# A change to a kernel

A Trainium2 kernel in raw Bass. Each change is traced through the code before it is run; then its result is given, and at the end why.

## The inputs

From the reference program:

~~~python
D_MODEL = 1024
BATCH = 1
SEQ = 512
DEPTH = 2
A_GROUPS = 8
A_GROUP_DIM = 64
A_WIDTH = A_GROUPS * A_GROUP_DIM
A_CHUNK = 128
B_HEADS = 8
B_HEAD_DIM = 64
B_WIDTH = B_HEADS * B_HEAD_DIM
B_BRANCHES = ((128, 1), (512, 4), (2048, 16))
B_BLOCK = 128
C_HEADS = 4
C_DK = 128
C_DV = 256
C_GATE_RANK = 16
C_TAU = 16.0
C_CHUNK = 64
D_FF = 2816
CONV_W = 3
EPS = 1e-6
NEG = -1e30
N_EVEN = (DEPTH + 1) // 2
N_ODD = DEPTH // 2
EVEN_IN = 2 * A_WIDTH + 3 * B_WIDTH
ODD_IN = 2 * C_HEADS * C_DK + 2 * C_HEADS * C_DV + C_GATE_RANK
N_HEADS_ATTN = 8
HEAD_DIM = 64
N_KV_GROUPS = 2
HEADS_PER_GROUP = N_HEADS_ATTN // N_KV_GROUPS
D_ATTN = N_HEADS_ATTN * HEAD_DIM
D_KV = N_KV_GROUPS * HEAD_DIM
D_CONV = D_MODEL - D_ATTN
CONV_WIDTH = 3
CMP_BLOCK = 32
CMP_STRIDE = 16
CMP_OVERLAP = CMP_BLOCK // CMP_STRIDE
CMP_HIDDEN = 256
SEL_BLOCK = 64
SEL_RATIO = SEL_BLOCK // CMP_STRIDE
N_SELECT = 16
WINDOW = 512
Q_BLOCK = 128
ROPE_THETA = 500000.0
ROPE_DIM = HEAD_DIM // 4
NEG_INF = -1e30
def setup_inputs(seed=0):
    out = dict(first_inputs(seed))
    for name, value in second_inputs(seed + 1).items():
        if name != "x":
            out[name + "_2"] = value
    return out
def setup_inputs(seed=0):
    import zlib
    import numpy as np
    out = dict(_drawn_inputs(seed))
    spreads = {}
    factors = {'ev_a_ln_b': 8.0,
     'ev_q_g': 5.195,
     'ev_k_g': 4.489,
     'ffn_conv_b': 4.357,
     'cmp_pe_k_2': 8.0,
     'cmp_pe_v_2': 2.941,
     'ffn2_norm_post_2': 2.714}
    for name, (base, spread) in spreads.items():
        noise = np.random.default_rng([zlib.crc32(name.encode()), seed]).standard_normal(out[name].shape)
        drawn = base * np.exp(spread * noise) if base else spread * noise
        out[name] = __import__('jax').numpy.asarray(drawn.astype(out[name].dtype))
    for name, factor in factors.items():
        out[name] = (out[name] * factor).astype(out[name].dtype)
    return out
~~~

## The kernel

This version passes the check below. Parts that the changes do not touch are left out, as marked.

~~~python
from contextlib import ExitStack
import numpy as np
import concourse.bass as bass
from concourse import mybir
F32 = mybir.dt.float32
F32R = mybir.dt.float32r
I32 = mybir.dt.int32
ALU = mybir.AluOpType
ACT = mybir.ActivationFunctionType
AX = mybir.AxisListType
P = 128
T = 512
# ... lines 13 to 15 left out
FT = FF // P
FPAIRS = FT // 2
EPS = 1e-6
NEG = -1e30
CW = 256
HD = 64
CHUNK = KT * CW
RING = 4
# ... lines 24 to 26 left out
TT = T // P
N_NORMS = 10
N_POST = 6
PC = {}
def _columns():
    at = 0
# ... lines 33 to 35 left out
        PC[name] = at
        at += n
    return at
PCOLS = _columns()
# ... lines 40 to 47 left out
class Count:
# ... lines 49 to 53 left out
    def __call__(self, sem, k=1):
# ... lines 55 to 57 left out
    def skip(self, sem, k=1):
        self.n[id(sem)] = self.n.get(id(sem), 0) + k
    def loop(self, eng, trips, body):
        before, marks = dict(self.n), (self.chunk, self.group)
# ... lines 62 to 83 left out
class Core:
    def __init__(self, nc, ctx):
        self.nc = nc
        def at(name, shape, offset, dt=F32, parts=P):
            t = nc.alloc_sbuf_tensor_at(name, [parts, *shape], dt, offset=offset)
            n = -(-int(np.prod(shape)) * 4 // 32) * 32
            return t, offset + n
# ... lines 91 to 96 left out
        MH = o
        self.hid_hi, o = at("hid_hi", [FT, T], MH, F32R)
        ML = o
# ... lines 100 to 102 left out
        self.w_lo, _ = at("w_lo", [RING, KT, CW], RAW, F32R)
        self.w_hi, o = at("w_hi", [RING, KT, CW], o, F32R)
        self.rstd, o = at("rstd", [T], o)
        self.acc, o = at("acc", [2, T], o)
        SC = o
        self.sq, o = at("sq", [2, T], SC)
        VA = o
        self.val, o = at("val", [2, T], VA)
        self.diag, _ = at("diag", [TT, P], o)
        self.gate, o = at("gate", [2, T + 2], o)
        self.par, o = at("par", [PCOLS], o)
        self.ident, o = at("ident", [P], o)
        self.ones, o = at("ones", [P], o)
        self.blockones, o = at("blockones", [P], o)
        self.stat, o = at("stat", [64], o)
        self.col, o = at("col", [8], o)
# ... lines 119 to 121 left out
        self.y, _ = at("y", [KT, T], HH)
        M1, M2 = MH + 8 * T * 4, ML + 8 * T * 4
        self.ev_qk, _ = at("ev_qk", [8, T], M1)
        self.ev_u, _ = at("ev_u", [4, T], M1 + 16384)
        self.ev_mask, _ = at("ev_mask", [T], M1 + 24576)
        self.tri, _ = at("tri", [P], M1 + 26624)
        self.ev_vx, _ = at("ev_vx", [TT, 512], M2)
        self.ev_bs, _ = at("ev_bs", [4, P], M2 + 8192)
        self.ev_vtok, _ = at("ev_vtok", [TT, 512], M2 + 16384)
        self.ev_ws, _ = at("ev_ws", [8, P], M2 + 24576)
        self.ev_mix, _ = at("ev_mix", [4, T], ML + 8192)
        self.ev_p = [at(f"ev_p{i}", [2, T], o)[0] for i, o in enumerate((M2, M2 + 4096, M2 + 10240))]
        self.ev_pT, _ = at("ev_pT", [2, 2, T], HL)
        self.od_q, _ = at("od_q", [4, T], M1)
        self.od_k, _ = at("od_k", [4, T], M1 + 8192)
        self.od_b, _ = at("od_b", [T], M1 + 16384)
        self.od_e1, _ = at("od_e1", [T], M1 + 18432)
        self.od_e2, _ = at("od_e2", [T], M1 + 20480)
        self.od_e3, _ = at("od_e3", [T], M1 + 22528)
        self.od_s0, _ = at("od_s0", [4, CW], M1 + 24576)
        self.od_vtok, _ = at("od_vtok", [TT, 1024], M2)
        self.od_at, _ = at("od_at", [TT, P], M2 + 18432)
        self.od_ga, _ = at("od_ga", [T], M2 + 20480)
        self.od_reset, _ = at("od_reset", [T], M2 + 22528)
        self.od_wa, _ = at("od_wa", [512], M2 + 24576)
        self.od_mask, _ = at("od_mask", [P], M2 + 26624, I32)
        self.od_decays, _ = at("od_decays", [4, 8], M2 + 27648)
        self.od_kstoks, _ = at("od_kstoks", [4, T], ML + 8192)
        self.od_s1, _ = at("od_s1", [3, CW], MH + 12288)
        self.od_t1, _ = at("od_t1", [T], ML)
        self.od_t2, _ = at("od_t2", [T], ML + 2048)
        self.od_r, _ = at("od_r", [8, T], MH)
        self.b_q, _ = at("b_q", [4, T], M1)
        self.b_qr, _ = at("b_qr", [4, T], M1 + 8192)
        self.b_flat, _ = at("b_flat", [1024], M1 + 12288)
# ... lines 157 to 162 stand in the diff
        self.b_k, _ = at("b_k", [2, T], M1 + 24576)
        self.b_cmask0, _ = at("b_cmask0", [TT, 4, 32], M1 + 24576)
        self.b_r, _ = at("b_r", [2, 2, T], M2)
        self.b_a_hi, _ = at("b_a_hi", [2, 16 * 64], M2 + 8192, F32R)
        self.b_a_lo, _ = at("b_a_lo", [2, 16 * 64], M2 + 16384, F32R)
        self.b_p, _ = at("b_p", [3, 2, T], M2)
        self.b_pT, _ = at("b_pT", [2, 2, T], M2 + 12288)
        self.b_oT, _ = at("b_oT", [4, T], M2 + 20480)
        self.b_w2k, _ = at("b_w2k", [2, P], M2 + 24576)
        self.b_w2v, _ = at("b_w2v", [2, HD], M2 + 25600)
        self.b_hT, _ = at("b_hT", [2, 2, 4, 32], M2 + 26112)
        self.b_kc, _ = at("b_kc", [32], M2 + 28160)
# ... lines 175 to 188 stand in the diff
        self.b_cmask, _ = at("b_cmask", [TT, 4, 32], ML + 13312, F32R)
        self.ps = [nc.alloc_psum_tensor(f"main{i}", [P, 2, T], F32) for i in range(2)]
        self.mp = [nc.alloc_psum_tensor(f"misc{i}", [P, 2, T], F32) for i in range(2)]
        self.m = [self.mp[i // 2][:, i % 2, :] for i in range(4)]
        self.score_slot = {}
        self.result_slot = {}
        def sem(name):
            return ctx.enter_context(nc.semaphore(name))
# ... lines 197 to 216 left out
        self.acc_ready = sem("acc_ready")
# ... lines 218 to 274 left out
        self.b_masks_loaded = sem("b_masks_loaded")
# ... lines 276 to 295 left out
        self.half_sq = sem("half_sq")
        self.half_ssq = sem("half_ssq")
# ... lines 298 to 301 left out
        self.masks_turned = sem("masks_turned")
        self.half_spread = sem("half_spread")
        self.half_diag = sem("half_diag")
        self.a_cmp_norm = sem("a_cmp_norm")
        self.a_oT = sem("a_oT")
        self.a_copied = sem("a_copied")
# ... lines 308 to 313 stand in the diff
        self.a_cmp_sub = sem("a_cmp_sub")
        self.a_cmp_exp = sem("a_cmp_exp")
        self.a_gate_exp = sem("a_gate_exp")
        self.a_val = sem("a_val")
        self.diag_ready = sem("diag_ready")
        self.spread_ready = sem("spread_ready")
        self.rstd_copied = sem("rstd_copied")
# ... lines 321 to 341 left out
def chunk_products(pe, n, c, acc, hi, lo, nk, k0=0, start=True, stop=True, wait_k=None, mt=2, at={}):
# ... lines 343 to 360 left out
def token_products(pe, n, c, acc, at={}):
# ... lines 362 to 393 left out
def token_sums(pe, bank, ones, src, start, stop):
    for i in range(TT):
        last = pe.matmul(bank[:, i:i + 1], src[:, i * P:(i + 1) * P], ones[:, 0:1],
                         start=start and i == 0, stop=stop and i == TT - 1)
    return last
def sum_squares(pe, n, c):
    n.skip(c.acc_ready, 5)
    pe.wait_ge(c.acc_ready, n(c.acc_ready))
    token_sums(pe, c.m[0], c.ones, c.acc[:, 0, :], True, True).then_inc(c.ssq_ready, 1)
def spread(pe, n, c):
    for i in range(TT):
        pe.wait_ge(c.diag_ready, n(c.diag_ready))
        last = pe.matmul(c.m[1][:, i * P:(i + 1) * P], c.ones[:, :], c.diag[:, i, :], start=True, stop=True)
    last.then_inc(c.spread_ready, 1)
def norm_hooks(pe, n, c):
    return {1: lambda: sum_squares(pe, n, c), 3: lambda: spread(pe, n, c)}
def first_pair(pe, n, c, accs):
    slots = [n.chunk % RING, (n.chunk + 1) % RING]
# ... lines 412 to 459 left out
    for _ in range(k):
# ... lines 461 to 464 left out
def last_sums(pe, n, c):
    pe.wait_ge(c.p_sqb, n(c.p_sqb, 4))
    token_sums(pe, c.m[0], c.ones, c.sq[:, 1, :], False, True).then_inc(c.ssq_ready, 1)
# ... lines 468 to 472 left out
    chunk_products(pe, n, c, slot_after_extra(pe, n, c), c.h_hi, c.h_lo, KT, at={1: lambda: spread(pe, n, c)})
    chunk_products(pe, n, c, slot_after_extra(pe, n, c), c.h_hi, c.h_lo, KT)
    def pair(e, i):
        for _ in range(2):
# ... lines 477 to 482 left out
        acc = group_slot(pe, n, c)
# ... lines 484 to 492 left out
def out_tensor(pe, n, c):
    def two_groups(e, i):
        for _ in range(2):
            chunk_products(e, n, c, group_slot(e, n, c), c.hid_hi, c.hid_lo, KT)
    chunk_products(pe, n, c, group_slot(pe, n, c), c.hid_hi, c.hid_lo, KT, wait_k=c.hid_lo_done)
# ... lines 498 to 500 left out
def split_next(act, n, c):
    s = n.chunk % RING
    act.wait_ge(c.w_loaded[s], n(c.w_loaded[s], 16))
    act.activation(c.w_hi[:, s, :, :].rearrange("p k n -> p (k n)"), c.stage[:, s, :], ACT.Copy)\
        .then_inc(c.w_hi_done, 1)
    n.chunk += 1
def norm_std(act, n, c):
    act.wait_ge(c.ssq_ready, n(c.ssq_ready))
    act.activation(c.col[:, 0:4], c.m[0][:, 0:4], ACT.Sqrt, bias=c.eps, scale=1.0 / D).then_inc(c.std_ready, 1)
def norm_copy(act, n, c):
    n.skip(c.acc_ready, 2)
    norm_std(act, n, c)
    act.wait_ge(c.spread_ready, n(c.spread_ready))
    act.activation(c.rstd[:, :], c.m[1][:, :], ACT.Copy).then_inc(c.rstd_copied, 1)
def next_h_scalar(act, n, c, m, ready, norm):
    if ready is not None:
        act.wait_ge(ready, n(ready))
    for j in range(2):
        col = PC["norm"] + norm * 8
        act.activation(tile(c.h_hi, 2 * m + j), tile(c.x, 2 * m + j), ACT.Copy,
                       scale=c.par[:, bass.ds(col + 2 * m + j, 1)]).then_inc(c.h_hi_done, 1)
    act.wait_ge(c.acc_ready, n(c.acc_ready))
    carry(act, c, True)
    act.activation(c.sq[:, :, :], two(c.x, m), ACT.Square).then_inc(c.sq_ready, 1)
def ffn_in_scalar(act, n, c, conv):
    def pair(e, i, last=False):
        e.wait_ge(c.gate_ready, n(c.gate_ready))
        if conv is not None:
            for j in range(2):
                f = 2 * i + j
                col = PC["fcw"] + conv * FT * 3
                e.activation(c.sq[:, j, :], c.gate[:, j, 0:T], ACT.Identity,
                             bias=c.par[:, bass.ds(PC["fcb"] + conv * FT + f, 1)],
                             scale=c.par[:, bass.ds(col + f, 1)]).then_inc(c.conv_tap, 1)
            e.wait_ge(c.conv_sum, n(c.conv_sum, 4))
            e.activation(c.sq[:, :, :], c.sq[:, :, :], ACT.Silu).then_inc(c.act_ready, 1)
        else:
            e.activation(c.sq[:, :, :], c.gate[:, :, 2:], ACT.Silu).then_inc(c.act_ready, 1)
# ... lines 539 to 542 left out
        e.activation(two(c.hid_hi, i), c.val[:, :, :], ACT.Copy).then_inc(c.hid_hi_done, 1)
# ... lines 544 to 550 left out
def result_scalar(act, n, c, chunks, norm, post):
# ... lines 552 to 557 left out
    for m in range(4):
        for _ in range(chunks):
            split_next(act, n, c)
        acc = c.ps[(c.result_slot[post] + m) % 2]
        if m < 3:
# ... lines 563 to 566 left out
            act.activation(out[:, 0, :], acc[:, 0, :], ACT.Square).then_inc(c.p_sqa, 1)
            act.wait_ge(c.p_yg, n(c.p_yg))
            act.activation(out[:, 1, :], acc[:, 1, :], ACT.Square).then_inc(c.p_sqb, 1)
        else:
            act.wait_ge(c.bank0_done, n(c.bank0_done))
            act.wait_ge(c.p_add, n(c.p_add))
            act.activation(c.sq[:, 0, :], acc[:, 0, :], ACT.Square).then_inc(c.p_sqa, 1)
            act.activation(c.col[:, 4:5], c.eps, ACT.Sqrt)
            act.wait_ge(c.chunk_done, n.chunk - AHEAD)
            act.activation(c.sq[:, 1, :], acc[:, 1, :], ACT.Square).then_inc(c.p_sqb, 1)
# ... lines 577 to 581 left out
    for k in range(KT):
        act.wait_ge(c.x_ready, n(c.x_ready))
        col = PC["norm"] + norm * 8 + k
        act.activation(c.h_hi[:, k, :], c.x[:, k, :], ACT.Copy, scale=c.par[:, col:col + 1])\
            .then_inc(c.h_hi_done, 1)
        if k == 1:
            act.activation(c.acc[:, :, :], two(c.x, 0), ACT.Square).then_inc(c.sq_ready, 1)
        if k in (3, 5):
            act.activation((c.sq, c.val)[k // 4][:, :, :], two(c.x, k // 2), ACT.Square).then_inc(c.sq_ready, 1)
        if k == 7:
            act.wait_ge(c.acc_ready, n(c.acc_ready, 2))
            act.activation(c.sq[:, :, :], two(c.x, 3), ACT.Square).then_inc(c.sq_ready, 1)
# ... lines 594 to 602 left out
def norm_recip(dve, n, c):
    norm_diag(dve, n, c)
    n.skip(c.spread_ready)
    dve.wait_ge(c.rstd_copied, n(c.rstd_copied))
# ... lines 607 to 624 left out
    col = PC["norm"] + norm * 8
# ... lines 626 to 631 left out
def ffn_in_vector(dve, n, c, conv):
    rstd = over_tiles(c.rstd[:, :])
# ... lines 634 to 683 left out
        col = PC["post"] + post * 8 + 2 * m + b
        return dve.tensor_scalar(c.y[:, 2 * m + b, :], acc[:, b, :], c.par[:, col:col + 1], None, ALU.mult)
    for m in range(4):
        acc = c.ps[n.slot()]
# ... lines 688 to 724 left out
        col = PC["norm"] + norm * 8 + k
# ... lines 726 to 751 left out
def even_tensor(pe, n, c, norm):
# ... lines 753 to 757 left out
    def zv(at={}):
# ... lines 759 to 782 left out
    def scores(s):
# ... lines 784 to 793 left out
        for hh in range(2):
            rows = slice(HD * hh, HD * hh + HD)
# ... lines 796 to 800 left out
        for hh in range(2):
# ... lines 802 to 826 left out
    z(at=norm_hooks(pe, n, c))
# ... lines 828 to 830 left out
    z(at={4: row_sums})
# ... lines 832 to 848 left out
def even_scalar(act, n, c, norm, a, out):
# ... lines 850 to 870 left out
    def centred_squares():
        act.wait_ge(c.xn_ready, 1)
        act.wait_ge(c.head_done, n(c.head_done))
        for t in range(TT):
            last = act.activation(c.sq[:, t % 2, :], c.ev_vx[:, t, :], ACT.Square, bias=c.stat[:, 40 + t:41 + t],
                                  accum_out=c.stat[:, 44 + t:45 + t])
# ... lines 877 to 887 left out
    def exps(s):
        m, i = EV_STEPS[s]
        for hh in range(2):
# ... lines 891 to 893 left out
            act.activation(p, p, ACT.Exp, bias=c.stat[:, u:u + 1], scale=-1.0,
                           accum_out=c.stat[:, 48 + u:49 + u]).then_inc(c.exp_ready, 1)
    def copies(s):
        m, i = EV_STEPS[s]
        for hh in range(2):
# ... lines 899 to 940 left out
def even_vector(dve, n, c, norm):
    rstd = over_tiles(c.rstd[:, :])
# ... lines 943 to 990 left out
        col = PC["lng"] + m
# ... lines 992 to 1007 left out
        for hh in range(2):
# ... lines 1009 to 1018 left out
        for hh in range(2):
# ... lines 1020 to 1072 left out
def odd_tensor(pe, n, c, norm):
# ... lines 1074 to 1108 left out
    def output(h):
        pe.wait_ge(c.attn_masked, h + 1)
        pe.wait_ge(c.state_ready, (N_CH - 1) * (h + 1))
        for k in range(2):
            bank = c.m[1 + k]
# ... lines 1114 to 1123 left out
    def sums(h):
# ... lines 1125 to 1127 left out
        last.then_inc(c.half_ssq, 1)
# ... lines 1129 to 1135 left out
    def zv(at={}):
# ... lines 1137 to 1139 left out
    z(at={**norm_hooks(pe, n, c), 7: lambda: logits(0)})
    z()
    z(at={4: lambda: turn(0), 5: lambda: logits(1)})
# ... lines 1143 to 1145 left out
    z(at={2: lambda: sums(0), 5: lambda: spread_head(0)})
    zv({0: lambda: turn(3), 2: lambda: attn(1), 5: lambda: late_kv(1), 7: lambda: output(1)})
    z(at={2: lambda: sums(1), 5: lambda: spread_head(1)})
    zv({2: lambda: attn(2), 5: lambda: late_kv(2), 7: lambda: output(2)})
    z(at={2: lambda: sums(2), 4: lambda: spread_head(2), 5: lambda: attn(3), 7: lambda: late_kv(3)})
    z(at={1: lambda: output(3), 4: lambda: sums(3), 6: lambda: spread_head(3)})
    out_tensor(pe, n, c)
def odd_scalar(act, n, c, norm, a, out):
# ... lines 1154 to 1156 left out
    def decay(h):
        bias = c.par[:, PC["ba"] + h:PC["ba"] + h + 1]
        act.wait_ge(c.logit_ready, n(c.logit_ready))
        act.activation(c.od_t1[:, :], c.m[3][:, :], ACT.Abs, bias=bias).then_inc(c.abs_ready, 1)
        act.wait_ge(c.abs_ready, n(c.abs_ready))
        act.activation(c.od_t1[:, :], c.od_t1[:, :], ACT.Exp, scale=-1.0).then_inc(c.abs_ready, 1)
        act.wait_ge(c.abs_ready, n(c.abs_ready))
        act.activation(c.od_t1[:, :], c.od_t1[:, :], ACT.Ln, bias=c.one).then_inc(c.ln_ready, 1)
    def exps(h):
        act.wait_ge(c.decay_ready, n(c.decay_ready))
        act.activation(c.od_e1[:, :], c.od_b[:, :], ACT.Exp, scale=1.0 / TAU).then_inc(c.od_exp, 1)
        act.wait_ge(c.left_ready, n(c.left_ready))
        act.activation(c.od_e3[:, :], c.od_e3[:, :], ACT.Exp, scale=1.0 / TAU).then_inc(c.od_exp, 1)
        act.activation(c.od_e2[:, :], c.od_b[:, :], ACT.Exp, scale=-1.0 / TAU).then_inc(c.od_exp, 1)
    def keys(h):
        act.wait_ge(c.ks_turned, n(c.ks_turned))
        act.activation(c.od_kstoks[:, h, :], c.m[3][:, :], ACT.Copy).then_inc(c.kstok_ready, 1)
    def squares(h):
        act.wait_ge(c.o_copied, n(c.o_copied))
        act.activation(c.sq[:, :, :], head_out(c, h)[:, :, :], ACT.Square).then_inc(c.head_sq, 1)
    def std(h):
        act.wait_ge(c.half_ssq, n(c.half_ssq))
# ... lines 1179 to 1189 left out
    def high(h):
        act.wait_ge(c.mixed, n(c.mixed))
        act.activation(c.hid_hi[:, 2 * h:2 * h + 2, :], head_out(c, h)[:, :, :], ACT.Copy).then_inc(c.hid_hi_done, 1)
# ... lines 1193 to 1242 left out
def odd_vector(dve, n, c, norm):
# ... lines 1244 to 1256 left out
    def decay(h):
        dve.wait_ge(c.ln_ready, n(c.ln_ready))
        dve.tensor_scalar(c.od_t2[:, :], c.m[3][:, :], c.par[:, PC["ba"] + h:PC["ba"] + h + 1], 0.0,
                          ALU.add, ALU.min).then_inc(c.od_chain, 1)
# ... lines 1261 to 1287 left out
    def states(h, js):
        dve.wait_ge(c.kv_ready, n(c.kv_ready))
        for j in js:
            if j == 0:
                dve.tensor_copy(state(c, 1), kv_cell(c, 0)).then_inc(c.state_ready, 1)
            else:
                dve.wait_ge(c.state_ready, n(c.state_ready))
                dve.scalar_tensor_tensor(state(c, j + 1), state(c, j), c.od_decays[:, h, j:j + 1],
                                         kv_cell(c, j), ALU.mult, ALU.add).then_inc(c.state_ready, 1)
# ... lines 1297 to 1393 left out
STEPS = nsa_steps()
N_STEPS = len(STEPS)
EXPS = [2 * len(brs) for _, _, brs in STEPS]
def exps_until(s):
    return sum(EXPS[:s])
def group_starts(s):
    return s == 0 or STEPS[s][0] != STEPS[s - 1][0]
def group_ends(s):
# ... lines 1402 to 1410 stand in the diff
    def compressed(kv):
        acc = group_slot(pe, n, c)
        pe.wait_ge(c.a_lo_done, n(c.a_lo_done))
        for half in range(2):
# ... lines 1415 to 1448 left out
        for t in range(TT):
            last = pe.transpose(c.m[3][:, t * P:(t + 1) * P], c.b_kv[:, 1, t * P:(t + 1) * P], c.ident[:, :])
        last.then_inc(c.tok_ready, 1)
# ... lines 1452 to 1458 stand in the diff
    def gates_turn():
        pe.wait_ge(c.gates_taken, n(c.gates_taken))
# ... lines 1461 to 1464 left out
    def scores(s):
        i, m, brs = STEPS[s]
        w = (i + 1) * P
        bank = c.ps[(s + c.score_slot[l]) % 2]
# ... lines 1469 to 1484 stand in the diff
        for hh in range(2):
            pe.wait_ge(c.a_norm, 2 * (N_STEPS * l + s) + hh + 1)
            pe.wait_ge(c.a_copied, 50 * l + 2 * s + hh + 1)
            for t in range(len(brs) * (i + 1)):
                last = pe.transpose(c.m[hh][:, t * P:(t + 1) * P], c.b_p[:, s % 3, hh, t * P:(t + 1) * P],
                                    c.ident[:, :])
            last.then_inc(c.a_probT, 1)
    def values(s):
        i, m, brs = STEPS[s]
        pe.wait_ge(c.a_copied, 50 * l + 2 * s + 4)
        for r, br in enumerate(brs):
            for j in range(i + 1):
                t = r * (i + 1) + j
                for hh in range(2):
                    last = pe.matmul(c.m[2 + i % 2][HD * hh:HD * hh + HD, m * P:(m + 1) * P],
                                     c.b_va[:, br, j, hh, :], c.b_pT[:, s % 2, hh, t * P:(t + 1) * P],
                                     start=False, stop=group_ends(s) and r == len(brs) - 1 and j == i)
        if group_ends(s):
# ... lines 1503 to 1509 stand in the diff
                    rows = slice(HD * hh, HD * hh + HD)
                    pe.matmul(c.mp[1][:, hh, i * P + m * 32:i * P + (m + 1) * 32],
                              c.b_q[rows, m, i * P:(i + 1) * P], c.b_kc[rows, :],
                              start=i == 0 and m == 0, stop=False)
        for hh in range(2):
# ... lines 1515 to 1517 left out
    def compressed_prob_turn():
        pe.wait_ge(c.a_cmp_norm, l + 1)
        for hh in range(2):
# ... lines 1521 to 1523 left out
            last.then_inc(c.a_probT, 1)
    def compressed_values(i):
# ... lines 1526 to 1529 left out
        if i < 2:
            pe.wait_ge(c.a_oT, 4 * l + 2 - i)
        for m in range(4):
            for hh in range(2):
# ... lines 1534 to 1543 stand in the diff
            last = pe.matmul(c.m[2][:, i * P:(i + 1) * P], c.ones[:, :], c.diag[:, i, :], start=True, stop=True)
        last.then_inc(c.half_spread, 1)
    first_pair(pe, n, c, [group_slot(pe, n, c), extra_slot(n, c)])
    chunk_products(pe, n, c, slot_after_extra(pe, n, c), c.h_hi, c.h_lo, KT, at={1: lambda: spread(pe, n, c)})
# ... lines 1548 to 1568 left out
    z()
    rope_was_read()
    gates_turn()
# ... lines 1572 to 1581 stand in the diff
    c.score_slot[l] = n.slot()
# ... lines 1583 to 1591 stand in the diff
        if s >= 3:
            if group_starts(s - 3):
                compressed_values(STEPS[s - 3][0])
            values(s - 3)
    def half(acc, s, k0, start, stop, at={}):
        for k in range(k0, k0 + 4):
            if k in at:
                at[k]()
            for m in range(2):
                w = (c.w_hi[:, s, k, m * P:(m + 1) * P], c.w_lo[:, s, k, m * P:(m + 1) * P])
                r = (c.hid_hi[:, k, :], c.hid_lo[:, k, :])
                for j, (a, b) in enumerate(((1, 0), (0, 1), (0, 0))):
                    last = pe.matmul(acc[:, m, :], w[a], r[b], start=start and k == k0 and j == 0,
# ... lines 1605 to 1614 stand in the diff
            last = pe.matmul(c.m[1][:, i * P:(i + 1) * P], c.ones[:, :], c.diag[:, i, :], start=True, stop=True)
        last.then_inc(c.half_spread, 1)
    c.result_slot[post] = n.slot()
    slots = [n.chunk % RING, (n.chunk + 1) % RING]
# ... lines 1619 to 1627 stand in the diff
        half(accs[j], slots[j], 0, False, True, at=tile_done if j == 0 else {}).then_inc(c.chunk_done, 1)
        n.chunk += 1
    chunk_products(pe, n, c, group_slot(pe, n, c), c.hid_hi, c.hid_lo, KT)
# ... lines 1631 to 1655 stand in the diff
        act.wait_ge(c.tok_ready, n(c.tok_ready))
        act.activation(c.b_va[:, b, :, :, :], c.m[3][:, :].rearrange("p (t g d) -> p t g d", t=TT, g=2),
                       ACT.Copy).then_inc(c.tok_copied, 1)
# ... lines 1659 to 1678 left out
    trig(c.b_cos)
    rounded(0)
    split_next(act, n, c)
# ... lines 1682 to 1694 stand in the diff
        last = act.activation(c.b_kc[r, 0:N_CMP], c.m[3][r, g * N_CMP:(g + 1) * N_CMP], ACT.Copy)
    last.then_inc(c.cmp_copied, 1)
# ... lines 1697 to 1714 stand in the diff
    split_next(act, n, c)
    for hh in range(2):
        act.wait_ge(c.a_probT, 50 * l + hh + 1)
        act.activation(c.b_pcT[:, hh, :], c.m[hh][:, :], ACT.Copy).then_inc(c.a_copied, 1)
    split_next(act, n, c)
    groups = 0
    half_done = n(c.half_done, 2)
    for s in range(N_STEPS + 4):
        if s >= 4 and group_ends(s - 4):
            i = STEPS[s - 4][0]
# ... lines 1725 to 1734 stand in the diff
            w = (i + 1) * P * len(brs)
            for hh in range(2):
                act.wait_ge(c.a_probT, 50 * l + 2 * s - 2 + hh + 1)
                act.activation(c.b_pT[:, (s - 2) % 2, hh, 0:w], c.m[hh][:, 0:w], ACT.Copy).then_inc(c.a_copied, 1)
# ... lines 1739 to 1766 stand in the diff
    act.wait_ge(c.half_ssq, n(c.half_ssq))
    act.activation(c.col[:, 0:4], c.m[0][:, 0:4], ACT.Sqrt, bias=c.eps, scale=1.0 / 512).then_inc(c.half_std, 1)
    for m in range(4):
        act.wait_ge(c.a_val, 4 * l + m + 1)
        act.activation(c.hid_hi[:, m, :], c.b_oT[:, m, :], ACT.Copy).then_inc(c.hid_hi_done, 1)
    n.skip(c.group_taken, 14)
    result_scalar(act, n, c, 1, norm, post)
def nsa_vector(dve, n, c, l, norm, post):
    def take(dst, scale=1.0, extra=False):
# ... lines 1776 to 1783 left out
    def step(ins):
        ins.then_inc(c.nsa_step, 1)
        dve.wait_ge(c.nsa_step, n(c.nsa_step))
# ... lines 1787 to 1796 left out
    def rope_k(b):
# ... lines 1798 to 1800 left out
        dve.tensor_tensor(c.b_ang[:, :], c.m[1][:, :], c.b_sin[:, :], ALU.mult).then_inc(c.rope_read, 1)
        dve.wait_ge(c.rope_read, n(c.rope_read))
        step(dve.tensor_tensor(k, k, c.b_ang[:, :], ALU.add))
# ... lines 1804 to 1810 stand in the diff
        dve.wait_ge(c.rope_read, n(c.rope_read))
        dve.wait_ge(c.nsa_step, n(c.nsa_step))
        q = c.b_qr[:, 2 * j:2 * j + 2, :]
        step(dve.tensor_tensor(q, q, c.val[:, :, :], ALU.add))
# ... lines 1815 to 1842 left out
    def hidden(kv):
        n.skip(c.chunk_done)
        dve.wait_ge(c.chunk_done, n(c.chunk_done))
        dve.tensor_copy(c.b_h[kv][0:BOTH, :], c.ps[n.slot()][0:BOTH, 0, 0:CW]).then_inc(c.group_taken, 1)
# ... lines 1847 to 1901 left out
    step(dve.tensor_reduce(cst, cells, AX.X, ALU.max, negate=True))
# ... lines 1903 to 1907 left out
    rows = c.b_cst[:, :, :].rearrange("p h (i m) -> p h i m", i=TT)
# ... lines 1909 to 1916 left out
    def shares(s):
        i, m, brs = STEPS[s]
        w = (i + 1) * P
        dve.wait_ge(c.a_prob, 64 * l + exps_until(s + 1))
        den = c.b_den[:, s % 4, :].rearrange("p (h b) -> p h b", h=2)[:, :, brs[0]:brs[-1] + 1]
        gate = c.b_g[:, i, 8 + 4 * m:12 + 4 * m].rearrange("p (h b) -> p h b", h=2)[:, :, brs[0]:brs[-1] + 1]
        step(dve.reciprocal(den, den))
# ... lines 1924 to 1960 stand in the diff
                                     c.hid_hi[:, 4 + m, :].bitcast(F32), ALU.mult, ALU.subtract)\
                .then_inc(c.hid_lo_done, 1)
    dve.wait_ge(c.half_std, n(c.half_std))
    step(dve.reciprocal(c.col[:, 0:4], c.col[:, 0:4]))
    for i in range(TT):
        last = dve.tensor_scalar(c.diag[:, i, :], c.ident[:, :], c.col[:, i:i + 1], None, ALU.mult)
# ... lines 1967 to 1979 left out
def build(nc, a, out, plan, n_chunks):
    ctx = ExitStack()
    with ctx:
# ... lines 1983 to 1992 left out
        def _(sp):
            n = Count()
            sp.dma_start(c.par[:, :], a["par"]).then_inc(c.params_loaded, 16)
# ... lines 1996 to 2035 left out
        def _(act):
# ... lines 2037 to 2039 left out
            act.dma_start(c.ones[:, :], a["ones"]).then_inc(c.ones_loaded, 16)
# ... lines 2041 to 2054 left out
def first_scalar(act, n, c, norm, a, out):
    for p in range(PARTS):
        act.wait_ge(c.w_part[p], 16)
        act.activation(c.w_hi[:, 0, 2 * p:2 * p + 2, :].rearrange("p k n -> p (k n)"),
                       c.stage[:, 0, p * PART:(p + 1) * PART], ACT.Copy).then_inc(c.part_hi, 1)
# ... lines 2060 to 2067 left out
    for m, t in enumerate((c.acc, c.sq, c.val, c.sq)):
        if m == 3:
            act.wait_ge(c.acc_ready, n(c.acc_ready, 2))
        act.activation(t[:, :, :], two(c.x, m), ACT.Square).then_inc(c.sq_ready, 1)
# ... lines 2072 to 2074 left out
        col = PC["norm"] + norm * 8 + k
# ... lines 2076 to 2108 left out
        after = 4 + 3 * (l + 1) if l == 0 else None
# ... lines 2110 to 2113 left out
def weight_chunks(w):
    rows, cols = w.shape
# ... lines 2116 to 2153 left out
def parameters(a):
    par = np.zeros((P, PCOLS), np.float32)
# ... lines 2156 to 2179 left out
def constants():
    p = np.arange(P)
    q, k = p[:, None], p[None, :]
    dist = q - np.arange(T)[None, :] + 384
# ... lines 2184 to 2188 left out
    cmask = np.full((P, TT, 4, 32), NEG, np.float32)
# ... lines 2190 to 2196 left out
            turn[h + d, h + d + 8] = 1
    return dict(
        ident=np.eye(P, dtype=np.float32), ones=np.ones((P, P), np.float32),
# ... lines 2200 to 2206 stand in the diff
    from concourse import mybir as _mybir
    from concourse.bass_utils import run_bass_kernel_spmd as _run
    a = {k: np.asarray(v) for k, v in inputs.items()}
# ... lines 2210 to 2229 left out
~~~

## The check

Each version is built for the chip and then run in the instruction-level simulator with its race detector on. The run must end, and the outputs must be finite and agree with the reference within bounds. A version can fail by a data race, a semaphore race, a deadlock, NaN or inf, wrong values, a read of memory that it has not written, or a refusal by the build. The simulator fills memory that was never written with NaN and refuses most reads of bytes that still belong to an earlier tile.

## Change 1, to the kernel above

~~~diff
--- before.py
+++ after.py
@@ -157,6 +157,7 @@
         self.b_u = [at("b_u0", [2, T], M1 + 20480)[0], at("b_u1", [2, T], ML + 8192)[0]]
         self.b_vbd, _ = at("b_vbd", [2, 4, HD], M1 + 16384)
         self.b_pcT, _ = at("b_pcT", [2, T], M1 + 18432)
+        self.b_amask, _ = at("b_amask", [T], M1 + 20480)
         self.b_den, _ = at("b_den", [4, 4], M1 + 24064)
         self.b_nmax, _ = at("b_nmax", [4, 4], M1 + 24128)
         self.b_cst, _ = at("b_cst", [2, 16], M1 + 24192)
@@ -175,14 +176,12 @@
         self.b_va, _ = at("b_va", [2, TT, 2, HD], MH)
         self.b_cos, _ = at("b_cos", [T], MH + 4160)
         self.b_g, _ = at("b_g", [TT, 24], MH + 6208)
-        self.b_mask, _ = at("b_mask", [P], MH + 6592, F32R)
         self.b_identr, _ = at("b_identr", [P], MH + 7104, F32R)
         self.b_valid, _ = at("b_valid", [1], MH + 7616)
         self.b_sin, _ = at("b_sin", [T], MH + 8192)
         self.b_ang, _ = at("b_ang", [T], MH + 10240)
         self.b_pos, _ = at("b_pos", [T], MH + 12288, I32)
         self.b_turn, _ = at("b_turn", [P], MH + 14336)
-        self.b_mask0, _ = at("b_mask0", [P], MH + 14848)
         self.b_y, _ = at("b_y", [4, T], ML)
         self.b_kv, _ = at("b_kv", [2, T], ML + 8192)
         self.b_h = [at("b_h0", [CW], ML + 12288)[0], at("b_h1", [CW], ML + 15360)[0]]
@@ -308,6 +307,7 @@
         self.a_norm = sem("a_norm")
         self.a_score = sem("a_score")
         self.a_max = sem("a_max")
+        self.a_sum = sem("a_sum")
         self.a_prob = sem("a_prob")
         self.a_probT = sem("a_probT")
         self.a_pv = sem("a_pv")
@@ -1402,9 +1402,11 @@
     return s == N_STEPS - 1 or STEPS[s][0] != STEPS[s + 1][0]
 def score_view(c, l, s):
     i, _, brs = STEPS[s]
+    return c.ps[(s + c.score_slot[l]) % 2]
+def step_prob(c, s, hh, r):
+    i, _, brs = STEPS[s]
     w = (i + 1) * P
-    t = c.ps[(s + c.score_slot[l]) % 2][:, :, 0:w * len(brs)]
-    return t if len(brs) == 1 else t.rearrange("p b (r k) -> p b r k", r=2)
+    return c.b_p[:, s % 3, hh, r * w:(r + 1) * w]
 def nsa_tensor(pe, n, c, l, norm, post):
     def z(**kw):
         chunk_products(pe, n, c, group_slot(pe, n, c), c.h_hi, c.h_lo, KT, **kw)
@@ -1452,7 +1454,7 @@
     def turn_q(j):
         pe.wait_ge(c.q_taken, n(c.q_taken))
         for k in range(2):
-            last = pe.matmul(c.m[1 + k][:, :], c.b_turn[:, :], c.b_q[:, 2 * j + k, :], start=True, stop=True)
+            last = pe.matmul(c.m[1 - j + k][:, :], c.b_turn[:, :], c.b_q[:, 2 * j + k, :], start=True, stop=True)
         last.then_inc(c.rope_ps, 1)
     def rope_was_read():
         pe.wait_ge(c.rope_read, n(c.rope_read))
@@ -1469,16 +1471,12 @@
         if s < 2:
             pe.wait_ge(c.group_taken, n.group - 1 + s)
         else:
-            pe.wait_ge(c.a_prob, 64 * l + exps_until(s - 1))
+            pe.wait_ge(c.a_max, 64 * l + exps_until(s - 1))
         for r, br in enumerate(brs):
             for hh in range(2):
                 rows = slice(HD * hh, HD * hh + HD)
-                pe.matmul(bank[:, hh, r * w:(r + 1) * w], c.b_qr[rows, m, i * P:(i + 1) * P],
-                          c.b_k[rows, br, 0:w], start=r == 0, stop=False)
-        for hh in range(2):
-            for r in range(len(brs)):
-                last = pe.matmul(bank[:, hh, r * w + i * P:r * w + (i + 1) * P], c.b_identr[:, :],
-                                 c.b_mask[:, :], start=False, stop=r == len(brs) - 1)
+                last = pe.matmul(bank[:, hh, r * w:(r + 1) * w], c.b_qr[rows, m, i * P:(i + 1) * P],
+                                 c.b_k[rows, br, 0:w], start=True, stop=True)
         last.then_inc(c.a_score, 1)
     def turn(s):
         i, m, brs = STEPS[s]
@@ -1503,7 +1501,7 @@
             last.then_inc(c.a_pv, 1)
     def compressed_scores():
         pe.wait_ge(c.cmp_copied, 2 * l + 1)
-        pe.wait_ge(c.masks_turned, 3 * (l + 1))
+        pe.wait_ge(c.masks_turned, 2 * (l + 1))
         for i in range(TT):
             for m in range(4):
                 for hh in range(2):
@@ -1534,10 +1532,8 @@
                 pe.matmul(c.m[2 + i % 2][HD * hh:HD * hh + HD, m * P:(m + 1) * P], c.b_vbd[:, hh, m, :],
                           c.b_pcT[:, hh, i * P:(i + 1) * P], start=m == 0, stop=False)
     def half_sums():
-        pe.wait_ge(c.half_sq, n(c.half_sq, 2))
-        for k in range(4):
-            last = token_sums(pe, c.m[2], c.ones, (c.sq, c.val)[k // 2][:, k % 2, :], k == 0, k == 3)
-        last.then_inc(c.half_ssq, 1)
+        pe.wait_ge(c.a_sum, 5 * l + 1)
+        token_sums(pe, c.m[2], c.ones, c.acc[:, 0, :], True, True).then_inc(c.half_ssq, 1)
     def half_spread():
         pe.wait_ge(c.half_diag, n(c.half_diag))
         for i in range(TT):
@@ -1572,10 +1568,10 @@
     z()
     pe.wait_ge(c.a_gate_exp, l + 1)
     turn_q(1)
-    rope_was_read()
     pe.wait_ge(c.tok_copied, n(c.tok_copied))
     compressed_scores()
     z()
+    rope_was_read()
     compressed_prob_turn()
     z()
     z()
@@ -1583,9 +1579,9 @@
     for s in range(N_STEPS + 3):
         if s < N_STEPS:
             scores(s)
-        if s == 3:
+        if s == 5:
             half_sums()
-        if s == 6:
+        if s == 8:
             half_spread()
         if 2 <= s < N_STEPS + 2:
             turn(s - 2)
@@ -1605,10 +1601,8 @@
                                      stop=stop and k == k0 + 3 and j == 2)
         return last
     def o_sums():
-        pe.wait_ge(c.a_oT, 4 * l + 4)
-        for k in range(4):
-            last = token_sums(pe, c.m[0], c.ones, (c.sq, c.val)[k // 2][:, k % 2, :], k == 0, k == 3)
-        last.then_inc(c.half_ssq, 1)
+        pe.wait_ge(c.a_sum, 5 * l + 5)
+        token_sums(pe, c.m[0], c.ones, c.acc[:, 1, :], True, True).then_inc(c.half_ssq, 1)
     def o_spread():
         pe.wait_ge(c.half_diag, n(c.half_diag))
         for i in range(TT):
@@ -1619,9 +1613,9 @@
     accs = [group_slot(pe, n, c), group_slot(pe, n, c)]
     pe.wait_ge(c.w_lo_done, n(c.w_lo_done))
     pe.wait_ge(c.hid_lo_done, n(c.hid_lo_done, 4))
-    half(accs[0], slots[0], 4, True, False, at={6: o_sums})
+    half(accs[0], slots[0], 4, True, False, at={7: o_sums})
     pe.wait_ge(c.w_lo_done, n(c.w_lo_done))
-    half(accs[1], slots[1], 4, True, False, at={5: o_spread})
+    half(accs[1], slots[1], 4, True, False, at={6: o_spread})
     first = n(c.hid_lo_done, 4) - 4
     tile_done = {k: (lambda k=k: pe.wait_ge(c.hid_lo_done, first + k + 1)) for k in range(4)}
     for j in range(2):
@@ -1631,25 +1625,27 @@
     chunk_halves(pe, n, c, group_slot(pe, n, c), c.hid_hi, c.hid_lo, KT, 0, True, lambda: first_sums(pe, n, c))
     last_sums(pe, n, c)
 def nsa_scalar(act, n, c, l, norm, post, a, out):
+    split_next(act, n, c)
+    n.skip(c.acc_ready, 2)
+    norm_std(act, n, c)
     act.wait_ge(c.nsa_free, n(c.nsa_free))
     act.dma_start(c.b_pos[:, :], a["pos"]).then_inc(c.pos_loaded, 16)
     act.dma_start(c.b_turn[:, :], a["b_turn"]).then_inc(c.turn_loaded, 16)
-    act.dma_start(c.b_mask0[:, :], a["b_mask"]).then_inc(c.b_masks_loaded, 16)
+    act.wait_ge(c.spread_ready, n(c.spread_ready))
+    act.activation(c.rstd[:, :], c.m[1][:, :], ACT.Copy).then_inc(c.rstd_copied, 1)
+    split_next(act, n, c)
     act.dma_start(c.b_cmask0[:, :, :, :], a["b_cmask"]).then_inc(c.b_masks_loaded, 16)
     act.dma_start(c.b_valid[:, :], a["b_valid"]).then_inc(c.b_masks_loaded, 16)
     act.dma_start(c.b_w2k[:, :, :], a["w2k"][l]).then_inc(c.w2_loaded, 16)
     act.dma_start(c.b_w2v[:, :, :], a["w2v"][l]).then_inc(c.w2_loaded, 16)
-    split_next(act, n, c)
-    split_next(act, n, c)
-    norm_copy(act, n, c)
     act.wait_ge(c.kc_taken, n(c.kc_taken))
     for par in range(2):
         for g in range(2):
             act.dma_start(c.b_r[64 * par:64 * par + 64, :, g, 0:T - par],
                           c.sq[64 * g:64 * g + 64, :, par:T]).then_inc(c.pairs_loaded, 16)
-    act.wait_ge(c.b_masks_loaded, n(c.b_masks_loaded, 48))
+    act.wait_ge(c.b_masks_loaded, n(c.b_masks_loaded, 32))
+    n.skip(c.b_masks_loaded, 16)
     act.activation(c.b_identr[:, :], c.ident[:, :], ACT.Copy).then_inc(c.masks_turned, 1)
-    act.activation(c.b_mask[:, :], c.b_mask0[:, :], ACT.Copy).then_inc(c.masks_turned, 1)
     act.activation(c.b_cmask[:, :, :, :], c.b_cmask0[:, :, :, :], ACT.Copy)\
         .then_inc(c.masks_turned, 1)
     def token_values(b):
@@ -1682,13 +1678,14 @@
     rounded(1)
     token_values(0)
     split_next(act, n, c)
+    split_next(act, n, c)
     gelu(0)
+    act.dma_start(c.b_amask[:, :], a["b_amask"]).then_inc(c.b_masks_loaded, 16)
     split_next(act, n, c)
     trig(c.b_sin)
     split_next(act, n, c)
     act.wait_ge(c.zeros_ready, l + 1)
     turned_h()
-    split_next(act, n, c)
     act.wait_ge(c.cmp_out, n(c.cmp_out))
     for g in range(2):
         r = slice(HD * g, HD * g + HD)
@@ -1697,18 +1694,17 @@
     gelu(1)
     split_next(act, n, c)
     turned_h()
-    split_next(act, n, c)
     act.wait_ge(c.cmp_out, n(c.cmp_out))
     for m in range(4):
         r = slice(32 * m, 32 * m + 32)
         last = act.activation(c.b_vbd[r, :, m, :], c.m[3][r, 0:P].rearrange("p (g d) -> p g d", g=2), ACT.Copy)
     last.then_inc(c.cmp_copied, 1)
+    split_next(act, n, c)
     token_values(1)
     split_next(act, n, c)
     act.wait_ge(c.gates_turned, n(c.gates_turned))
     act.activation(c.b_g[:, :, :].rearrange("p t h -> p (t h)"), c.m[1][:, 0:TT * 24], ACT.Exp, scale=-1.0)\
         .then_inc(c.a_gate_exp, 1)
-    split_next(act, n, c)
     split_next(act, n, c)
     act.wait_ge(c.a_cmp_sub, l + 1)
     act.activation(c.b_p[:, 2, :, :], c.b_p[:, 2, :, :], ACT.Exp).then_inc(c.a_cmp_exp, 1)
@@ -1725,10 +1721,9 @@
             bank = c.m[2 + i % 2][:, :].rearrange("p (m q) -> p m q", m=4)
             act.wait_ge(c.a_pv, 4 * l + groups + 1)
             act.activation(c.b_oT[:, :, i * P:(i + 1) * P], bank, ACT.Copy)
-            for j in range(2):
-                last = act.activation((c.sq, c.val)[j][:, :, i * P:(i + 1) * P], bank[:, 2 * j:2 * j + 2, :],
-                                      ACT.Square)
-            last.then_inc(c.a_oT, 1)
+            if groups >= 1:
+                act.wait_ge(c.a_sum, 5 * l + 1 + groups)
+            act.activation(c.sq[:, 0, :].rearrange("p (m q) -> p m q", m=4), bank, ACT.Square).then_inc(c.a_oT, 1)
             groups += 1
         if 2 <= s < N_STEPS + 2:
             i, m, brs = STEPS[s - 2]
@@ -1739,28 +1734,27 @@
         if s < N_STEPS:
             i, m, brs = STEPS[s]
             w = (i + 1) * P
-            act.wait_ge(c.a_max, N_STEPS * l + s + 1)
             for hh in range(2):
                 for r, br in enumerate(brs):
-                    u = hh * len(brs) + r
-                    act.activation(c.b_p[:, s % 3, hh, r * w:(r + 1) * w],
-                                   c.ps[(s + c.score_slot[l]) % 2][:, hh, r * w:(r + 1) * w],
-                                   ACT.Exp, bias=c.b_nmax[:, s % 4, u:u + 1],
-                                   accum_out=c.b_den[:, s % 4, 2 * hh + br:2 * hh + br + 1]).then_inc(c.a_prob, 1)
+                    u = 2 * hh + br
+                    act.wait_ge(c.a_max, 64 * l + exps_until(s) + hh * len(brs) + r + 1)
+                    act.activation(step_prob(c, s, hh, r), step_prob(c, s, hh, r), ACT.Exp, scale=-1.0,
+                                   bias=c.b_nmax[:, s % 4, u:u + 1],
+                                   accum_out=c.b_den[:, s % 4, u:u + 1]).then_inc(c.a_prob, 1)
         if s == 2:
             act.wait_ge(c.conv_done, n(c.conv_done))
             for j in range(2):
                 act.activation((c.sq, c.val)[j][:, :, :], c.b_y[:, 2 * j:2 * j + 2, :], ACT.Square)\
                     .then_inc(c.half_sq, 1)
-        if s == 4:
+        if s == 6:
             act.wait_ge(c.half_ssq, n(c.half_ssq))
             act.activation(c.col[:, 0:4], c.m[2][:, 0:4], ACT.Sqrt, bias=c.eps, scale=1.0 / 512)\
                 .then_inc(c.half_std, 1)
-        if 9 <= s < 13:
-            if s == 9:
+        if 11 <= s < 15:
+            if s == 11:
                 act.wait_ge(c.half_done, half_done)
-            col = PC["con"] + 4 * l + s - 9
-            act.activation(c.hid_hi[:, s - 5, :], c.b_y[:, s - 9, :], ACT.Copy, scale=c.par[:, col:col + 1])\
+            col = PC["con"] + 4 * l + s - 11
+            act.activation(c.hid_hi[:, s - 7, :], c.b_y[:, s - 11, :], ACT.Copy, scale=c.par[:, col:col + 1])\
                 .then_inc(c.hid_hi_done, 1)
         if s == N_STEPS:
             act.activation(c.col[:, 4:5], c.eps, ACT.Sqrt)
@@ -1804,7 +1798,7 @@
     def rope_q(j):
         dve.wait_ge(c.rope_ps, n(c.rope_ps))
         for k in range(2):
-            last = dve.tensor_tensor(c.b_qr[:, 2 * j + k, :], c.m[1 + k][:, :], c.b_sin[:, :], ALU.mult)
+            last = dve.tensor_tensor(c.b_qr[:, 2 * j + k, :], c.m[1 - j + k][:, :], c.b_sin[:, :], ALU.mult)
         last.then_inc(c.rope_read, 1)
         dve.tensor_tensor(c.val[:, :, :], c.b_q[:, 2 * j:2 * j + 2, :], over_tiles(c.b_cos[:, :]), ALU.mult)\
             .then_inc(c.nsa_step, 1)
@@ -1924,37 +1918,56 @@
         step(dve.tensor_tensor(den, den, gate, ALU.mult))
         for hh in range(2):
             for r, br in enumerate(brs):
-                p = c.b_p[:, s % 3, hh, r * w:(r + 1) * w]
+                p = step_prob(c, s, hh, r)
                 u = 2 * hh + br
                 last = dve.tensor_scalar(p, p, c.b_den[:, s % 4, u:u + 1], None, ALU.mult)
             last.then_inc(c.a_norm, 1)
-    for s in range(N_STEPS + 1):
+    def group_sums(s):
+        g = 3 - STEPS[s][0]
+        i = STEPS[s][0]
+        dve.wait_ge(c.a_oT, 4 * l + g + 1)
+        dve.tensor_reduce(c.acc[:, 1, i * P:(i + 1) * P], c.sq[:, 0, :].rearrange("p (m q) -> p q m", m=4), AX.X,
+                          ALU.add).then_inc(c.a_sum, 1)
+    for s in range(N_STEPS + 5):
         if s < N_STEPS:
-            k = len(STEPS[s][2])
-            out = c.b_nmax[:, s % 4, 0:2 * k]
+            i, _, brs = STEPS[s]
+            w = (i + 1) * P
             dve.wait_ge(c.a_score, 25 * l + s + 2)
-            dve.tensor_reduce(out if k == 1 else out.rearrange("p (b r) -> p b r", b=2), score_view(c, l, s),
-                              AX.X, ALU.max, negate=True).then_inc(c.a_max, 1)
+            if s == 0:
+                dve.wait_ge(c.b_masks_loaded, 48 * (l + 1))
+            if s >= 2:
+                dve.wait_ge(c.a_probT, 50 * l + 2 * s - 2)
+            for hh in range(2):
+                for r, br in enumerate(brs):
+                    dve.tensor_tensor_reduce(step_prob(c, s, hh, r), score_view(c, l, s)[:, hh, r * w:(r + 1) * w],
+                                             c.b_amask[:, T - w:T], -1.0, 3e38, ALU.add, ALU.min,
+                                             c.b_nmax[:, s % 4, 2 * hh + br:2 * hh + br + 1]).then_inc(c.a_max, 1)
         if s == 0:
             gated(1)
             signal(c.conv_done)
-        if s >= 1:
+        if 1 <= s <= N_STEPS:
             shares(s - 1)
-        if s == 5:
+        if s == 4:
+            dve.wait_ge(c.half_sq, n(c.half_sq, 2))
+            step(dve.tensor_tensor(c.sq[:, :, :], c.sq[:, :, :], c.val[:, :, :], ALU.add))
+            dve.tensor_tensor(c.acc[:, 0, :], c.sq[:, 0, :], c.sq[:, 1, :], ALU.add).then_inc(c.a_sum, 1)
+        if s >= 5 and s - 5 < N_STEPS and group_ends(s - 5):
+            group_sums(s - 5)
+        if s == 7:
             dve.wait_ge(c.half_std, n(c.half_std))
             step(dve.reciprocal(c.col[:, 0:4], c.col[:, 0:4]))
             for i in range(TT):
                 last = dve.tensor_scalar(c.diag[:, i, :], c.ident[:, :], c.col[:, i:i + 1], None, ALU.mult)
             last.then_inc(c.half_diag, 1)
-        if 7 <= s < 9:
-            if s == 7:
+        if 9 <= s < 11:
+            if s == 9:
                 dve.wait_ge(c.half_spread, n(c.half_spread))
-            x = c.b_y[:, 2 * s - 14:2 * s - 12, :]
+            x = c.b_y[:, 2 * s - 18:2 * s - 16, :]
             dve.tensor_tensor(x, x, over_tiles(c.m[2][:, :]), ALU.mult).then_inc(c.half_done, 1)
-        if s == 9:
+        if s == 11:
             dve.wait_ge(c.half_done, n(c.half_done, 2))
-        if 10 <= s < 14:
-            m = s - 10
+        if 12 <= s < 16:
+            m = s - 12
             col = PC["con"] + 4 * l + m
             dve.wait_ge(c.hid_hi_done, n(c.hid_hi_done))
             dve.scalar_tensor_tensor(c.hid_lo[:, 4 + m, :], c.b_y[:, m, :], c.par[:, col:col + 1],
@@ -2200,7 +2213,7 @@
         blockones=(q // HD == k // HD).astype(np.float32), tri=(q <= k).astype(np.float32),
         ev_mask=ev_mask.astype(np.float32), od_reset=reset,
         od_mask=((q // C_CHUNK == k // C_CHUNK) & (q <= k)).astype(np.int32),
-        b_mask=np.where(q >= k, 0, NEG).astype(np.float32), b_cmask=cmask,
+        b_amask=np.where(dist >= 0, 0, NEG).astype(np.float32), b_cmask=cmask,
         b_valid=(q >= 31).astype(np.float32), b_turn=turn)
 def kernel(**inputs):
     import concourse.bacc as _bacc
~~~

### Trace

1. Hunks in order.
- Layout: `b_amask` [T] added at `M1 + 20480`; `b_mask` and `b_mask0` removed.
- New semaphore `a_sum`.
- `score_view` returns a whole PSUM pair; `step_prob` names a slice of `b_p`.
- `turn_q` and `rope_q`: banks `m[1 - j + k]`.
- `scores`: the mask matmuls go; `a_prob` wait becomes `a_max`.
- `compressed_scores`: `masks_turned` 3 becomes 2 per layer.
- `half_sums` and `o_sums`: read `acc`, wait `a_sum`.
- `rope_was_read` moves behind `compressed_scores` and one `z()`; half sums and spread go to s = 5 and 8; `o_sums` and `o_spread` to k = 7 and 6.
- ACT: norm and `split_next` calls reordered; a DMA of `b_amask` after `gelu(0)`; one `Square` per group; Exp in place on `b_p`.
- DVE: `tensor_tensor_reduce` masks and takes the maximum; `group_sums`; later half-norm steps.
- Constants: `b_amask` from `dist`.

2. Layout first: what else lies under `b_amask`? The helper `at` gives prod(shape) * 4 bytes per partition. `b_amask` is 512 * 4 = 2048 bytes, M1+20480 to M1+22528. Neighbours in the same hunk:
- `b_u[0]`, [2, T] at M1+20480: 4096 bytes, M1+20480 to 24576.
- `b_vbd`, [2, 4, 64] at M1+16384: 2048 bytes, ending at 18432.
- `b_pcT`, [2, T] at M1+18432: 4096 bytes, ending at 22528.

So `b_pcT[:, 1, :]` starts at 18432 + 2048 = 20480, precisely the bytes of `b_amask`. `b_u[0]` also covers them. Do the lifetimes keep them apart?

3. Lifetime of `b_pcT`. ACT writes it with
`act.wait_ge(c.a_probT, 50 * l + hh + 1)` and `act.activation(c.b_pcT[:, hh, :], c.m[hh][:, :], ACT.Copy)`.
The copy for hh = 1 fills all 512 columns. PE reads it in `compressed_values` through `c.b_pcT[:, hh, i * P:(i + 1) * P]`, for i = 3 down to 0. The call is made when `group_starts(s - 3)` holds, so the last of them comes late in the step loop. `b_pcT` is therefore live through most of the loop.

4. Lifetime of `b_amask`. It is loaded once per layer: `act.dma_start(c.b_amask[:, :], a["b_amask"]).then_inc(c.b_masks_loaded, 16)`, after `gelu(0)` and before the copy to `b_pcT`. DVE reads `c.b_amask[:, T - w:T]` at every step from s = 0 to s = 23. For i = 3, w = 512, so every column is read. The two lifetimes overlap completely.

5. Does any wait order DMA write and ACT copy? ACT does `wait_ge(c.b_masks_loaded, n(c.b_masks_loaded, 32))` before this DMA, then `n.skip(c.b_masks_loaded, 16)`; it waits for the first 32 only. The third 16 are awaited by DVE: `if s == 0: dve.wait_ge(c.b_masks_loaded, 48 * (l + 1))`. That is in DVE's step loop. The `a_probT` that ACT waits for comes from `compressed_prob_turn`, behind `a_cmp_norm`, which the compressed softmax before that loop must supply. No printed edge leads from the DMA's completion to the copy. The Trainium skill's page on DMA puts a transfer's ordering in its completion semaphore, so issue earlier on the ACT queue does not order the landing. Two unordered writes to the same bytes follow.

6. Is the DVE read ordered with the copy? At s = 0 DVE waits `a_score` 25l + 2, from `scores(0)`. For s = 0 PE waits `group_taken` and issues matmuls; the printed lines there ask nothing of `a_copied`. The first `a_copied` wait printed on PE is in `turn(0)`, issued at s = 2, or in the lines of `compressed_values`. So ACT's copy of `b_pcT[:, 1, :]` and DVE's first read of `b_amask` are also unordered. That is a second race over the same bytes. On a schedule where the DMA lands early, the mask is replaced by compressed probabilities and the causal cut disappears, giving wrong values; where it lands late, `b_pcT` for hh = 1 is replaced by mask numbers.

7. `b_u[0]`: do its readers end before the DMA? `gelu` and the end of `hidden` are left out, so whether the last access of `b_u0` is awaited cannot be told. This remains open and is not needed.

8. The new arithmetic. Output is (score + mask) * -1, reduced by min from 3e38, so `b_nmax` is minus the maximum. Exp with scale -1 and that bias gives exp(score - max). For mask column T - w + j, dist = q - (512 - w + j) + 384 = q + 128i - j, which is the causal test. One tensor input is PSUM, one SBUF, which the PSUM page permits. The arithmetic would be right with an intact mask.

9. Counts. `50` in `a_copied` gives 24 steps, and 64 exps split as sixteen one-branch and eight two-branch steps. `a_max` now rises 64 per layer, matching `exps_until`. DVE's reuse of `b_p` slot s % 3 waits `a_probT` 50l + 2s - 2, that is the compressed pair plus turns through s - 3: enough. `a_sum` rises once at s = 4 and once per group, 5 per layer, which fits `5 * l + 5`.

10. Could the new waits lock? Groups end at s = 7, 15, 19, 23. ACT handles them at s = 11, 19, 23, 27, inside `N_STEPS + 4`; DVE sums at 12, 20, 24, 28, inside `N_STEPS + 5`. For the half norm: ACT squares at 2, DVE adds at 4, PE sums at 5, ACT root at 6, DVE diag at 7, PE spread at 8, DVE product at 9 and 10, ACT copies at 11. Each step feeds a later one; no cycle appears.

11. Banks. `turn_q(1)` now writes m[0] and m[1], while `compressed_scores` writes `mp[1]`, that is m[2] and m[3]; `rope_was_read` then precedes `compressed_prob_turn`, which writes m[0] and m[1]. That ordering closes the move.

12. Weighing. The certain fault is `b_amask` lying on `b_pcT[:, 1, :]` with both live at once. Its DMA write against ACT's copy, and ACT's copy against DVE's read, lack ordering waits in the printed lines. Wrong values would come only at the output comparison, while the race detector meets the conflicting accesses during the run, in the first such layer. The forecast is a data race, with wrong values second.

Verdict before the run: it fails with a data race (chance of passing: 4 in 100).

### Result

The version failed with a data race.

~~~text
RaceCondition: Single-core race (core 0)
WRITE(b_pcT_108) without proper synchronization with prior op WRITE(b_amask_109) that updates b_masks_loaded to 48, but this WRITE only waited on b_masks_loaded >= 32. The prior op is SDMA packets on HWDGE queue of Activation (qActDynamicHW) engines 0,1,2,3,4,5,6,7,8,9,10,11,12,13,14,15 (#20 on engine 0).
Prior Instruction I-13779 : ACT DMACopy out=[dt.float32@b_amask_109_set:[[512, 128], [1, 512]]] in=[dt.float32@in_b_amask_set:[[512, 128], [1, 512]]] queue=qActDynamicHW mode=Copy oob_is_err=True cce_op=AluOpType.bypass single_packet=False ant_dge_precooked=True  update:S[b_masks_loaded]+=16
Current Instruction I-13822 : ACT Activation wait:S[a_probT]>=2 out=[dt.float32@b_pcT_108_set+512:[[1024, 128], [1, 512]]] in=[dt.float32@misc0_set+512:[[1024, 128], [1, 512]], 0, 1, 0] func=ActivationFunctionType.Copy  update:S[a_copied]++1
~~~

## Trying a fix

Steps 2 and 5 found this fault. I-13779 fills `b_amask` and raises `b_masks_loaded` to 48; I-13822 writes `b_pcT` from element 512, the same bytes, after only >= 32. As both tiles live through the loop, they need separate bytes: another wait cannot cure it.

~~~diff
--- before.py
+++ after.py
@@ -157,9 +157,9 @@
         self.b_u = [at("b_u0", [2, T], M1 + 20480)[0], at("b_u1", [2, T], ML + 8192)[0]]
         self.b_vbd, _ = at("b_vbd", [2, 4, HD], M1 + 16384)
-        self.b_pcT, _ = at("b_pcT", [2, T], M1 + 18432)
-        self.b_amask, _ = at("b_amask", [T], M1 + 20480)
-        self.b_den, _ = at("b_den", [4, 4], M1 + 24064)
-        self.b_nmax, _ = at("b_nmax", [4, 4], M1 + 24128)
-        self.b_cst, _ = at("b_cst", [2, 16], M1 + 24192)
+        self.b_amask, _ = at("b_amask", [T], M1 + 18432)
+        self.b_pcT, _ = at("b_pcT", [2, T], M1 + 20480)
+        self.b_den, _ = at("b_den", [4, 4], MH + 6592)
+        self.b_nmax, _ = at("b_nmax", [4, 4], MH + 6656)
+        self.b_cst, _ = at("b_cst", [2, 16], MH + 6720)
         self.b_k, _ = at("b_k", [2, T], M1 + 24576)
         self.b_cmask0, _ = at("b_cmask0", [TT, 4, 32], M1 + 24576)
~~~

`b_amask` takes M1+18432 to 20480, clear of `b_u0`; `b_pcT` takes 20480 to 24576, where `b_k` begins. The three small tiles end at MH+6848, inside the bytes freed by `b_mask`, between `b_g` and `b_identr`. `hid_hi[:, 3]` covers them only after `a_val`, as it does `b_g`. The late `b_pcT` write should follow the last use of `b_u0`. No count changes; a hidden fault in the reordered waits is the main risk. Chance of passing: 79 in 100.

The patched version deadlocked.

~~~text
DeadlockException: Deadlock detected!
simulate(): machine quiescent with 57 timeline(s) still parked — deadlock:
  core 0 I-14078: parked on SemWait { wait: SyncWait { sync_type: semaphore, id: 227, ant_name: Some("a_val"), wait_mode: sem_ge_imm, wait_value: Some(1), wait_reg: None }, receive_overhead_ns: 8 }
  core 0 I-14080: parked on DeviceAcquire { device: Engine { engine: Activation, component: WAIT_STAGE }, role: OTHER, parts: DeviceParts { mask: 65535, mode: 0 } }
  core 0 I-14082: parked on DeviceAcquire { device: Engine { engine: Activation, component: WAIT_STAGE }, role: OTHER, parts: DeviceParts { mask: 65535, mode: 0 } }
  core 0 I-14084: parked on DeviceAcquire { device: Engine { engine: Activation, component: WAIT_STAGE }, role: OTHER, parts: DeviceParts { mask: 65535, mode: 0 } }
[cut]
~~~

### A second try, on top of the first

The race is gone; the moved tiles cured it, and a hidden fault now shows. The cut message leaves ACT waiting for `a_val` >= 1, just past the root of the output norm. The change's hunks for `nsa_scalar` remove five `split_next` calls and add four: two for two at the head, one added after `token_values(0)`, one gone after each `turned_h()`, one added after `cmp_copied`, one gone after `a_gate_exp`. No printed change lowers what the other engines consume. ACT is thus one chunk short at `a_val`, and its next split stands behind that wait. Likely the left-out low split on GpSimd lacks its `w_hi_done`, or PE stops at `w_lo_done` before `half(accs[1], ...)`; then `o_spread` and `a_val` never come. Putting back the call after `a_gate_exp` restores the old count from there on.

~~~diff
--- before.py
+++ after.py
@@ -1707,4 +1707,5 @@
         .then_inc(c.a_gate_exp, 1)
     split_next(act, n, c)
+    split_next(act, n, c)
     act.wait_ge(c.a_cmp_sub, l + 1)
     act.activation(c.b_p[:, 2, :, :], c.b_p[:, 2, :, :], ACT.Exp).then_inc(c.a_cmp_exp, 1)
~~~

Up to `a_gate_exp` the added and removed splits balance, so two calls before the `a_cmp_sub` wait give every later chunk its former place on ACT, and the first two chunks of the output product are split before `a_val`. PE's `rope_was_read` now follows one `z()`, which asks for nothing from this split that it did not ask before. The message is cut, so a different stalled wait, or a fault later in the run, remains possible. Chance of passing: 83 in 100.

The patched version passed the check.

The pass confirms both repairs: separate bytes for `b_amask` and `b_pcT`, and the fifth `split_next`; the patched version was not run on a chip. The patch cures both faults and adds no wait but the one inside `split_next`. It gives up the change's removal of one split after `a_gate_exp`. That the other engines still need that chunk rests partly on left-out lines; the pass bears it out. Whether GpSimd or PE stopped first, and that the late `b_pcT` write follows the last use of `b_u0`, rest on left-out lines; the tries marked both as likely only.

## Why change 1 failed

The rule comes from the Trainium skill's page on DMA: data has landed only at the full completion count, and issue order on the queue alone is no substitute for it. Before the change the mask was loaded into `b_mask0` and copied to `b_mask`, neither of which shares bytes with `b_pcT`, so the `b_pcT` copy needed no such count.

A chip would be harmed in either order: mask first, and the copy has destroyed it before DVE's reads from s = 3; mask later, and DVE's s = 0 wait means it has landed on the probabilities before PE's `compressed_values` at s = 3. A wait alone would not help.

The second fault has a rule of counts. Engines that hand the same weight chunks along must agree on how many are handed over before a wait that depends on their use. The five calls that the change took from `nsa_scalar` were matched by four, and an engine cannot reach its next split while it stands at a wait which that split must release.

The trace in hindsight. Step 2 decided the race with the byte sums, and step 5 found the missing wait; the fault came in the first layer as step 12 forecast. Recounted and sound: `a_max` 64 per layer, group ends 7, 15, 19, 23, `a_sum` five per layer.

The trace missed the second fault. Step 1 lists the `split_next` calls as reordered without counting them, and step 10 looks for a cycle among the new waits alone, whereas the deadlock came from a call taken away.

Step 6 states a second race, ACT's copy against DVE's first mask read, as certain; it rests on finding no edge in the printed lines, many of DVE's lines before its step loop are left out, and the result does not show it. The patched version does not have it, since the two buffers no longer share bytes. Step 7's doubt about `b_u[0]` and the DMA disappears in the patched version, where `b_amask` no longer touches those bytes. Steps 9 and 10 rested on `nsa_steps`, which is left out; the patched version keeps those step numbers and ended its run.

To carry over. When a change places a new buffer at a hand-chosen offset, add up the byte ranges of every buffer there and compare lifetimes; for one filled by DMA, find which wait for the full count comes before any other access to those bytes. When a change moves calls that feed a counted pipeline, count those removed and those added.
